# A change to a kernel

A Trainium2 kernel in raw Bass. Each change is traced through the code before it is run; then its result is given, and at the end why.

## The inputs

From the reference program:

~~~python
D_MODEL = 2048
BATCH = 1
SEQ = 256
DEPTH = 1
DEC_BATCH = 8
DEC_SEQ = 8
PAST_LEN = 256
PAGE_SIZE = 128
F32 = jnp.float32
N_META = 16
RMS_EPS = 1e-6
M_H = 4
M_DK = 128
M_DV = 256
M_CHUNK = 64
F_BIAS_INIT = 3.0
A_H = 8
A_DH = 128
IDX_H = 16
IDX_D = 64
TOPK_MAX = 256
Q_BLOCK = 128
REL_BUCKETS = 32
REL_MAX_DIST = 128
PEER_H = 8
PEER_DQ = 256
N_KEYS = 128
N_EXPERTS = N_KEYS * N_KEYS
PEER_TOPK = 16
PEER_BLOCK = 128
IN_SPLITS = (M_H * M_DK, M_H * M_DK, M_H * M_DV, M_H * M_DV, M_H, M_H,
             A_H * A_DH, A_H * A_DH, A_H * A_DH, IDX_H * IDX_D, IDX_D, IDX_H)
P_IN = sum(IN_SPLITS)
MIX = M_H * M_DV + A_H * A_DH
kernel_name = 'mlstm_dsa_peer_hybrid_step'
_drawn_inputs = setup_inputs
def setup_inputs(seed: int = 0) -> dict:
    key = jax.random.key(seed)
    ks = jax.random.split(key, 24)
    n_pages = PAST_LEN // PAGE_SIZE
    n_used = DEC_BATCH * n_pages
    n_pool = n_used + max(1, n_used // 4)
    def nrm(k, shape, s):
        return jax.random.normal(k, shape, F32) * s
    page_table = jax.random.permutation(ks[8], n_pool)[:n_used].reshape(DEC_BATCH, n_pages).astype(jnp.int32)
    return {
        'x_prompt': nrm(ks[0], (BATCH, SEQ, D_MODEL), 1.0),
        'x_sample': nrm(ks[1], (DEC_BATCH, DEC_SEQ, D_MODEL), 1.0),
        'cache_k': nrm(ks[2], (DEPTH, n_pool, PAGE_SIZE, A_H, A_DH), 1.0),
        'cache_v': nrm(ks[3], (DEPTH, n_pool, PAGE_SIZE, A_H, A_DH), 1.0),
        'cache_kidx': nrm(ks[4], (DEPTH, n_pool, PAGE_SIZE, IDX_D), 1.0),
        'state_C': nrm(ks[5], (DEPTH, DEC_BATCH, M_H, M_DK, M_DV), 0.1),
        'state_n': nrm(ks[6], (DEPTH, DEC_BATCH, M_H, M_DK), 0.1),
        'state_m': nrm(ks[7], (DEPTH, DEC_BATCH, M_H), 1.0),
        'page_table': page_table,
        'meta_tokens': nrm(ks[9], (N_META, D_MODEL), 1.0),
        'rel_bias': nrm(ks[10], (REL_BUCKETS, A_H), 0.5),
        'final_norm_g': 1.0 + nrm(ks[11], (D_MODEL,), 0.02),
        'norm1_g': 1.0 + nrm(ks[12], (DEPTH, D_MODEL), 0.02),
        'w_in': nrm(ks[13], (DEPTH, D_MODEL, P_IN), D_MODEL ** -0.5),
        'b_i': nrm(ks[14], (DEPTH, M_H), 0.1),
        'b_f': F_BIAS_INIT + nrm(ks[15], (DEPTH, M_H), 0.1),
        'mh_norm_g': 1.0 + nrm(ks[16], (DEPTH, M_H * M_DV), 0.02),
        'w_out': nrm(ks[17], (DEPTH, MIX, D_MODEL), MIX ** -0.5),
        'norm2_g': 1.0 + nrm(ks[18], (DEPTH, D_MODEL), 0.02),
        'peer_wq': nrm(ks[19], (DEPTH, D_MODEL, PEER_H * PEER_DQ), D_MODEL ** -0.5),
        'peer_k1': nrm(ks[20], (DEPTH, PEER_H, N_KEYS, PEER_DQ // 2), (PEER_DQ // 2) ** -0.5),
        'peer_k2': nrm(ks[21], (DEPTH, PEER_H, N_KEYS, PEER_DQ // 2), (PEER_DQ // 2) ** -0.5),
        'peer_u': nrm(ks[22], (DEPTH, N_EXPERTS, D_MODEL), D_MODEL ** -0.5),
        'peer_v': nrm(ks[23], (DEPTH, N_EXPERTS, D_MODEL), PEER_H ** -0.5),
    }
def setup_inputs(seed=0):
    import zlib
    import numpy as np
    out = dict(_drawn_inputs(seed))
    spreads = {}
    factors = {'final_norm_g': 8.423, 'b_f': 8.0, 'mh_norm_g': 3.107, 'norm2_g': 3.274}
    for name, (base, spread) in spreads.items():
        noise = np.random.default_rng([zlib.crc32(name.encode()), seed]).standard_normal(out[name].shape)
        drawn = base * np.exp(spread * noise) if base else spread * noise
        out[name] = __import__('jax').numpy.asarray(drawn.astype(out[name].dtype))
    for name, factor in factors.items():
        out[name] = (out[name] * factor).astype(out[name].dtype)
    return out
~~~

## The kernel

This version passes the check below. Parts that the changes do not touch are left out, as marked.

~~~python
from contextlib import ExitStack
import numpy as np
import concourse.bass as bass
from concourse import mybir
ALU = mybir.AluOpType
ACT = mybir.ActivationFunctionType
F32 = mybir.dt.float32
I32 = mybir.dt.int32
U32 = mybir.dt.uint32
FR = mybir.dt.float32r
AX_X = mybir.AxisListType.X
P = 128
D = 2048
KC = D // P
META, SEQ, SB, ST = 16, 256, 8, 8
TP = META + SEQ
TS = SB * ST
T = TP + TS
N = SEQ + TS
MH, DK, DV = 4, 128, 256
AH, DH = 8, 128
IH, ID = 16, 64
TOPK_P = 64
PAST, PAGE = 256, 128
TOPK_S = (PAST + ST) // 4
KS = PAST + ST
# ... lines 27 to 30 left out
NEG = -1.0e30
GONE = -3.0e38
# ... lines 33 to 35 left out
J_MQ, J_MK, J_MV, J_MO, J_AQ, J_AK, J_AV, J_IQ = 0, 4, 8, 16, 24, 32, 40, 48
NJ = 56
# ... lines 38 to 59 left out
def constants():
# ... lines 61 to 76 left out
    out["same_t"] = (p % ST)[:, None] == np.tile(np.arange(ST), SB)[None]
    ht = np.arange(AH * ST)
# ... lines 79 to 83 left out
    at, packed, col = {}, [], 0
    for name, a in out.items():
        at[name] = (col, a.shape)
# ... lines 87 to 89 left out
def plan_jobs():
    jobs = []
# ... lines 92 to 95 left out
    jobs = [("natki",)]
    jobs += [("nat", i, q) for i in range(4) for q in range(7)]
# ... lines 98 to 117 stand in the diff
        for key, at_ in (("sL", q), ("sP", q - 1)):
            if 0 <= at_ < SB:
# ... lines 120 to 130 left out
    order, home, turn, used = {}, {}, {}, [0] * 8
    for n, (key, b) in enumerate(jobs):
# ... lines 133 to 135 left out
def build(nc, a, o, consts, const_at):
# ... lines 137 to 139 left out
    def at(name, offset, shape, dt=F32):
        return nc.alloc_sbuf_tensor_at(name, shape, dt, offset=base + offset, align_bytes=4)
# ... lines 142 to 146 left out
    TOTAL = sum(ROUNDS)
# ... lines 148 to 153 left out
    def tail_sync(sp, out):
        def half_read(r):
            part, row = r // (2 * KC), r % (2 * KC)
            key = ("wo", "wq")[part % 2]
# ... lines 158 to 162 left out
        def weight_rows(w, part, rows_=range(2 * KC)):
# ... lines 164 to 192 left out
    def tail_tensor(pe, open_bank, close, flip):
# ... lines 194 to 209 left out
        def product(part, lhs, beside):
            key = ("wo", "wq")[part % 2]
# ... lines 212 to 386 left out
    def tail_vector(dve, link):
# ... lines 388 to 445 left out
        def row_out(t):
# ... lines 447 to 450 left out
            for d in range(4):
                part = slice(512 * d, 512 * d + 512)
                ins = nc.vector.scalar_tensor_tensor(h1[t][0:w, part], accs[t][d][0:w, :], yst[0:w, 1:2], gf[0:w, part], ALU.mult, ALU.mult)
# ... lines 454 to 510 left out
        def beside():
            point[0] += 1
            last = min(rounds_by(point[0]), TOTAL)
# ... lines 514 to 536 left out
    with ctx:
        NC0 = 3 * P
        c0 = at("c0", 0, [P, NC0])
        ident, ones, iota = c0[:, 0:P], c0[:, P:2 * P], c0[:, 2 * P:3 * P]
# ... lines 541 to 544 left out
        PR = 29696
        CH = T * 4
        projT = at("projT", PR, [P, NJ, T])
        xnat = at("xnat", PR, [P, 3, D])
        WR = PR + NJ * CH
# ... lines 550 to 554 left out
        NR = WR + 33024 + KC * CH
        mv_nat = at("mv_nat", NR, [P, 4, MH, DV + 1])
        av_nat = at("av_nat", NR + 16448, [P, 4, AH * DH])
        mk_nat = at("mk_nat", WR + 16448, [P, 4, MH * DK])
# ... lines 559 to 566 left out
        def const(name):
            c, shape = const_at[name]
            return c1[0:shape[0], c - NC0:c - NC0 + shape[1]]
        C0 = [at(f"C0_{s}", WR + s * 8224, [P, SB, DV + 1]) for s in range(2)]
        rows = 20992
        mrow = at("mrow", rows, [MH, T])
        rrow = at("rrow", rows + CH, [MH, T])
        crow = at("crow", rows + 2 * CH, [MH, T])
        wrow = at("wrow", rows + 3 * CH, [MH, T])
        erow = at("erow", rows + 4 * CH, [MH, T])
        iwT = at("iwT", rows + 5 * CH, [IH, T])
# ... lines 578 to 585 left out
        ikT = at("ikT", NR + 38400, [P, T])
        bs_raw = at("bs_raw", NR + 39744, [AH * ST, KS])
        cc = WR + 31232
        ccol = at("ccol", cc, [P, 4, MH])
        ecol = at("ecol", cc + 64, [P, 3, MH])
        wcol = at("wcol", cc + 112, [P, 2, IH])
        n0 = at("n0", cc + 240, [P, SB, MH])
        abc = at("abc", cc + 368, [P, SB])
        st = at("st", cc + 400, [P, 8])
# ... lines 595 to 602 left out
        nout = at("nout", WR + 33024 + 20480, [SB * MH, P])
        ML = PR + J_MV * CH
        decay = at("decay", ML, [P, 3, SEQ])
        gated = at("gated", ML + 3072, [P, 3, SEQ])
        hnorm = [at(f"hnorm{s}", ML + 6144 + 1024 * s, [P, DV]) for s in range(2)]
        kw = at("kw", ML + 8192, [P, 3, DK])
        cout = at("cout", ML + 9728, [P, DV])
# ... lines 610 to 642 stand in the diff
        h1 = [at(f"h1_{n}", 8192 + 8192 * n, [P, D]) for n in range(3)]
        rows_in = [at(f"rows_in{n}", 32768 + 16384 * n, [P, 2 * D]) for n in range(NG)]
        diag = [at(f"diag{n}", 98304 + 512 * n, [P, P]) for n in range(ND)]
        wk = [at(f"wk{n}", 100352 + 4096 * n, [P, HD]) for n in range(NW)]
        TK = 124928
# ... lines 648 to 658 left out
        ssq = at("ssq", TK + 3040, [P, 4])
# ... lines 660 to 676 left out
        accs = [bank[4:8], bank[0:4], bank[4:8]]
        rb_dram = nc.dram_tensor("rb_dram", (AH, RW), F32).ap()
# ... lines 679 to 685 stand in the diff
            "decay_done", "kw_done", "hn", "ssq", "rms", "cout_sent", "c_in0", "c_in1", "c_sent0", "c_sent1",
            "qz_zero", "kwz_done", "natk_sent0", "natk_sent1", "out_sent", "row_sent", "relu_used", "logit_done",
# ... lines 688 to 695 left out
        def take(eng, key):
            eng.wait_ge(mm_ready, JOB[key] + 1)
            return bank[HOME[key]]
        def give(ins, key):
            return ins.then_inc(bank_free[HOME[key]], 1)
        def evacuated(eng, key):
            eng.wait_ge(bank_free[HOME[key]], TURN[key] + 1)
        def banks_idle(eng, key, which=range(8)):
# ... lines 704 to 713 left out
        scale_k = float(DK) ** -0.5
# ... lines 715 to 719 left out
        def _(sp):
# ... lines 721 to 779 left out
            for i, (_, w_) in enumerate(NAT):
                sp.dma_start(rows_out("kidx", i), nki[0:w_, i, :]).then_inc(S["ki_sent"], 16)
            for i, (_, w_) in enumerate(NAT):
                evacuated(sp, ("nat", i, 3))
                evacuated(sp, ("nat", i, 2))
                sp.dma_start(rows_out("v", i), av_nat[0:w_, i, :]).then_inc(S["v_sent"], 16)
# ... lines 786 to 789 left out
            def load_C(h):
                s = h % 2
                sp.dma_start(C0[s][:, :, 0:DV], a["state_C"][0][:, h].rearrange("b k v -> k b v")).then_inc(S[f"c_in{s}"], 16)
# ... lines 793 to 802 stand in the diff
                    sp.wait_ge(S[f"c_sent{s}"], 16 * (h // 2 + 1))
                    sp.wait_ge(S["nsa_done"], h + 1)
                    load_C(h + 2)
            sp.dma_start(o["m_prompt"][0].rearrange("a h -> h a"), mrow[:, TP - 1:TP], allow_slow_non_contiguous=True).then_inc(S["m_sent"], 16)
            sp.dma_start(o["m_sample"][0].rearrange("b h -> h b"),
                         mrow[:, TP:T].rearrange("h (b t) -> h b t", t=ST)[:, :, ST - 1], allow_slow_non_contiguous=True).then_inc(S["m_sent"], 16)
# ... lines 809 to 811 left out
            for s in range(2):
                sp.wait_ge(S[f"c_sent{s}"], 32)
                sp.wait_ge(S[f"natk_sent{s}"], 64)
            sp.wait_ge(S["cout_sent"], 64)
# ... lines 816 to 822 left out
            for b in range(SB):
                for g in range(2):
                    sp.dma_start(kiT[:, b, P * g:P * g + P], a["kidx_t"][page[2 * b + g]]).then_inc(S["ki_in"], 16)
            sp.wait_ge(S["m_sent"], 32)
# ... lines 827 to 843 left out
        def _(pe):
            def open_bank(key):
                if TURN[key]:
                    pe.wait_ge(bank_free[HOME[key]], TURN[key])
                return bank[HOME[key]]
            def close(mm):
                mm.then_inc(mm_ready, 1)
            def flip(out_, in_, rows):
                return pe.transpose(out_, in_, ident[0:rows, 0:rows])
# ... lines 853 to 860 left out
            def weight_tile(n):
                w, t0 = tile_width(n), tile_tokens(n)
# ... lines 863 to 866 left out
                if n >= 4:
                    name, count = evacuated_by(n - 4)
# ... lines 869 to 899 left out
            for n in range(TILES - 4, TILES):
                name, count = evacuated_by(n)
                pe.wait_ge(S[name], count)
# ... lines 903 to 921 left out
            for i in range(2):
                mm = flip(b[:, IH * i:IH * i + IH], iwT[:, META + P * i:META + P * i + P], IH)
# ... lines 924 to 936 stand in the diff
                        w = NAT[j][1]
                        evacuated(pe, ("mS", h, j))
# ... lines 939 to 941 left out
                pe.wait_ge(S["kw_done"], h + 1)
                for j in range(3):
# ... lines 944 to 992 stand in the diff
                        pe.wait_ge(S["prob_done"], k + 1)
# ... lines 994 to 999 stand in the diff
                        b = open_bank(("aO", i, h - 3))
                        evacuated(pe, ("aP", i, h - 3))
                        for j in range(3):
# ... lines 1003 to 1020 stand in the diff
                if q < SB:
                    b = open_bank(("sL", q))
# ... lines 1023 to 1025 left out
                    rows_ = b[0:AH * ST, 0:KS]
# ... lines 1027 to 1063 left out
        def _(act):
            steps = [0]
            def link(ins):
                steps[0] += 1
                ins.then_inc(S["act_step"], 1)
                act.wait_ge(S["act_step"], steps[0])
# ... lines 1070 to 1085 left out
            def tile_out(n):
                act.wait_ge(S["proj_mm"], n + 1)
                t0 = tile_tokens(n)
# ... lines 1089 to 1108 left out
            for n in range(TILES + 2):
# ... lines 1110 to 1117 left out
                elif n == 9:
                    act.wait_ge(S["rows_done"], 1)
                    nc.scalar.activation(erow[:], mrow[:], ACT.Exp, scale=-1.0)
                    nc.scalar.activation(wrow[:, TP:T], wrow[:, TP:T], ACT.Exp).then_inc(S["rows_exp"], 1)
                elif n == 30:
                    name, count = evacuated_by(J_MO + 2 + 5)
                    act.wait_ge(S[name], count)
# ... lines 1125 to 1129 left out
            for i, (_, w) in enumerate(NAT):
                for q in (2, 3, 4, 5):
                    if q >= 4 and i:
                        act.wait_ge(S[f"natk_sent{q % 2}"], 16 * i)
# ... lines 1134 to 1166 stand in the diff
                        nc.scalar.copy(probT[k % 2][:, 0:2, :], b[:, 0:2 * P].rearrange("p (n w) -> p n w", n=2))
                        give(nc.scalar.copy(probT[k % 2][0:META, 2, :], b[0:META, 2 * P:3 * P]), ("aP", i, h - 2))
# ... lines 1169 to 1177 stand in the diff
                    act.wait_ge(S["logitS_done"], q + 1)
                    nc.scalar.activation(logitS[q % 2][:], logitS[q % 2][:], ACT.Exp, bias=stS[:, q % 2:q % 2 + 1],
# ... lines 1180 to 1193 left out
        def _(pool):
            evacuated(pool, ("gcols",))
            pool.wait_ge(S["proj_mm"], TILES)
            nc.gpsimd.memset(mv_nat[:, :, :, DV:DV + 1], 1.0).then_inc(S["ones_set"], 1)
            evacuated(pool, ("nat", 3, 3))
            nc.gpsimd.memset(qz[:], 0.0).then_inc(S["qz_zero"], 1)
            evacuated(pool, ("nout",))
            nc.gpsimd.memset(wz[:], 0.0)
            nc.gpsimd.memset(iqz[:], 0.0).then_inc(S["iqz_zero"], 1)
            pool.wait_ge(S["iqz_zero"], 1)
            for n in range(2):
                rows_ = slice(ID * n, ID * n + ID)
                for c in range(IH // 2):
                    ins = nc.gpsimd.tensor_copy(iqz[rows_, :, (2 * c + n) * ST:(2 * c + n + 1) * ST],
                                                projT[rows_, J_IQ + c, TP:T].rearrange("p (b t) -> p b t", t=ST))
# ... lines 1209 to 1215 stand in the diff
            for h in range(AH):
                ins = nc.gpsimd.tensor_copy(qpad[:, :, (TS + ST) * h:(TS + ST) * h + ST], projT[:, J_AQ + h, TP:T].rearrange("p (b t) -> p b t", t=ST))
            ins.then_inc(S["qpad_done"], 1)
            for q in range(SB):
                if q >= 2:
                    take(pool, ("sL", q - 2))
                nc.gpsimd.tensor_copy(kT[q % 2][:, :, PAST:KS], projT[:, J_AK:J_AK + AH, TP + ST * q:TP + ST * q + ST]).then_inc(S["knew_done"], 1)
            tail_pool(pool)
        @block.vector
        def _(dve):
            steps = [0]
            def link(ins):
                steps[0] += 1
                ins.then_inc(S["vec_step"], 1)
                dve.wait_ge(S["vec_step"], steps[0])
            def mean(key, turn, width):
                b = take(dve, key)
                give(nc.vector.tensor_scalar(rnorm[:, 0:width], b[:, 0:width], 1.0 / D, EPS, ALU.mult, ALU.add), key)
                dve.wait_ge(S["rnorm_sqrt"], turn + 1)
                nc.vector.reciprocal(rnorm[:, 0:width], rnorm[:, 0:width]).then_inc(S["rnorm_done"], 1)
                dve.wait_ge(S["rnorm_done"], turn + 1)
# ... lines 1237 to 1242 left out
            def tile_out(n):
                dve.wait_ge(S["proj_mm"], n + 1)
                t0 = tile_tokens(n)
                nc.vector.tensor_copy(projT[:, n - 2, t0:T], bank[n % 4][:, t0:T]).then_inc(S["proj_hi"], 1)
            def gate_inputs():
# ... lines 1248 to 1250 left out
                nc.vector.tensor_scalar(mrow[:], b[32:32 + MH, 0:T], bf[:, 0:1], None, ALU.add).then_inc(S["gate_rows"], 1)
# ... lines 1252 to 1319 left out
            give(nc.vector.tensor_copy(wcol[:], b[:, 0:2 * IH].rearrange("p (i h) -> p i h", i=2)), ("wcol",))
            b = take(dve, ("n0",))
# ... lines 1322 to 1336 stand in the diff
                nc.vector.tensor_scalar(ht[0:rows_, :], ht[0:rows_, :], s0, None, ALU.mult).then_inc(S["hn"], 1)
            def mix_in(b, h, width, col, key):
                for c in range(2):
                    ins = nc.vector.scalar_tensor_tensor(mix[col // P][:, 2 * h + c, :], b[:, c * width:(c + 1) * width], gcol[:, 48 + 2 * h + c:49 + 2 * h + c],
                                                         projT[:, J_MO + 2 * h + c, META + col:META + col + width], ALU.mult, ALU.mult)
                give(ins, key)
            for n in range(2):
                dve.wait_ge(S[f"natk_sent{n}"], 64)
# ... lines 1345 to 1361 stand in the diff
                    give(nc.vector.scalar_tensor_tensor(gated[0:w, j, :], b[0:w, 0:SEQ], scale_k, decay[0:w, j, :], ALU.mult, ALU.mult), ("mS", h, j))
                for j in range(3):
# ... lines 1364 to 1429 stand in the diff
                        if k >= 3:
                            take(dve, ("aP", (k - 3) // AH, (k - 3) % AH))
# ... lines 1432 to 1455 stand in the diff
            left = TOPK_S
            while left > 0:
                link(nc.vector.max(top8S[:], scoreS[:]))
                if left < 8:
                    link(nc.vector.memset(top8S[:, left:8], GONE))
                link(nc.vector.match_replace(scoreS[:], top8S[:], scoreS[:], GONE))
# ... lines 1462 to 1467 stand in the diff
                        take(dve, ("sP", q - 2))
                    b = take(dve, ("sL", q))
                    give(nc.vector.scalar_tensor_tensor(logitS[q % 2][:], b[0:AH * ST, 0:KS], scale_a, biasS[:], ALU.mult, ALU.add), ("sL", q))
                    evacuated(dve, ("sL", q))
                    nc.vector.tensor_reduce(stS[:, q % 2:q % 2 + 1], logitS[q % 2][:], AX_X, ALU.max, negate=True).then_inc(S["logitS_done"], 1)
                if q:
# ... lines 1474 to 1477 left out
                    nc.vector.tensor_scalar(logitS[n % 2][:, 0:PAST], logitS[n % 2][:, 0:PAST], top8S[:, n % 2:n % 2 + 1], None, ALU.mult).then_inc(S["probS_done"], 1)
            b = take(dve, ("sQ",))
            for h in range(AH):
                ins = nc.vector.tensor_tensor(pzn[:, h, :].rearrange("p (n t) -> p n t", t=ST),
# ... lines 1482 to 1530 left out
~~~

## The check

Each version is built for the chip and then run in the instruction-level simulator with its race detector on. The run must end, and the outputs must be finite and agree with the reference within bounds. A version can fail by a data race, a semaphore race, a deadlock, NaN or inf, wrong values, a read of memory that it has not written, or a refusal by the build. The simulator fills memory that was never written with NaN and refuses most reads of bytes that still belong to an earlier tile.

## Change 1, to the kernel above

~~~diff
--- before.py
+++ after.py
@@ -98,20 +98,20 @@
     jobs += [("cols",), ("wcol",), ("n0",), ("bs",)]
     for h in range(MH):
         jobs += [("mR", h)] + [("mS", h, j) for j in range(3)]
-        jobs += [("mN", h, 0), ("mN", h, 1), ("mC", h)]
-        jobs += [("mT", h, 0), ("mT", h, 1)]
-    for h in range(MH):
-        jobs += [("sR", h), ("sW", h), ("sS", h), ("sN", h), ("sT", h)]
-        jobs += [("sC", h, b) for b in range(SB)]
+        jobs += [("sR", h), ("sW", h), ("sS", h)]
+        jobs += [("mN", h, 0), ("mN", h, 1), ("mC", h), ("sN", h), ("mT", h, 0), ("mT", h, 1)]
+        for b in range(SB):
+            jobs += [("sC", h, b), ("ix", *divmod(SB * h + b, IH))]
+        jobs += [("sT", h)]
     jobs += [("nout",)]
     for i in range(2):
-        jobs += [("ix", i, h) for h in range(IH)]
+        jobs += [("wrep",)] if i else []
         for h in range(AH + 3):
             jobs += [("aL", i, h)] if h < AH else []
+            jobs += [("sI", h)] if h < SB and i else []
             jobs += [("aP", i, h - 2)] if 2 <= h < AH + 2 else []
+            jobs += [("sScore",)] if h == AH and i else []
             jobs += [("aO", i, h - 3)] if h >= 3 else []
-    jobs += [("wrep",)]
-    jobs += [("sI", b) for b in range(SB)] + [("sScore",)]
     jobs = early + [(key, n % 8) for n, key in enumerate(jobs)]
     lane = 0
     for q in range(SB + 2):
@@ -610,33 +610,39 @@
         AV = PR + J_AV * CH
         qz = at("qz", AV, [P, SB * (TS + ST)])
         kwz = at("kwz", AV + 2304, [TS, SB, DK])
+        relu = [at(f"relu{s}", AV + 6400 + s * 1088, [P, TP]) for s in range(3)]
+        hnormS = at("hnormS", AV + 9664, [TS, DV])
+        decayS = at("decayS", WR + 54016, [TS, TS])
+        gatedS = at("gatedS", WR + 54272, [TS, TS])
+        TS0 = NR + 32832
+        score = at("score", TS0, [P, TP])
+        keep = [at(f"keep{i}", TS0 + 1088 * (i + 1), [P, TP]) for i in range(2)]
+        top8 = at("top8", TS0 + 3264, [P, 8])
+        sqS = at("sqS", TS0 + 3296, [TS, DV])
+        stM = at("stM", TS0 + 4320, [TS, 3])
         MX = WR + 33024
         natk = [at(f"natk{s}", MX + s * 2048, [P, 512]) for s in range(2)]
         nki = at("nki", MX + 8320, [P, 4, ID])
         bt = at("bt", 8192, [P, AH, BTW])
-        score = at("score", AV, [P, TP])
-        keep = at("keep", AV + 1088, [P, TP])
-        top8 = at("top8", AV + 2176, [P, 8])
-        relu = [at(f"relu{s}", AV + 2208 + s * 1088, [P, TP]) for s in range(3)]
         logit = [at(f"logit{s}", o_, [P, TP]) for s, o_ in enumerate((AV + 5472, AV + 6560, ML))]
         probT = [at(f"probT{s}", AV + 7648 + s * 1536, [P, 3, P]) for s in range(2)]
         SI = PR + 16384
         iqz = at("iqz", SI, [P, SB, P])
         kiT = at("kiT", SI + 4096, [P, SB, KS])
-        reluS = at("reluS", NR + 8448, [P, SB, KS])
+        reluS = at("reluS", WR, [P, SB, KS])
         wz = at("wz", SI + 12544, [P, SB * (TS + ST)])
         kT = [at(f"kT{s}", o_, [P, AH, KS]) for s, o_ in enumerate((NR, 124928))]
         pz = at("pz", NR + 16896, [P, 2, AH, 2 * TS - ST])
         vpage = [at(f"vpage{s}", PR + s * 8192, [P, 2, AH * DH]) for s in range(2)]
-        pzn = at("pzn", NR + 37000, [TS, AH, TS])
-        newS = at("newS", NR + 39048, [AH * ST, TS])
-        same8 = at("same8", NR + 39304, [TS, SB])
+        pzn = at("pzn", NR + 38400, [TS, AH, TS])
+        newS = at("newS", NR + 40448, [AH * ST, TS])
+        same8 = at("same8", NR + 40704, [TS, SB])
         qpad = at("qpad", AV, [P, SB, AH * (TS + ST)])
         SW = PR + J_AQ * CH
-        scoreS = at("scoreS", SW, [TS, KS])
-        keepS = at("keepS", SW + 1056, [TS, KS])
+        scoreS = at("scoreS", 134432, [TS, KS])
+        keepS = at("keepS", TS0 + 4352, [TS, KS])
         biasS = at("biasS", 133376, [AH * ST, KS])
-        top8S = at("top8S", SW + 3168, [TS, 8])
+        top8S = at("top8S", TS0 + 5408, [TS, 8])
         logitS = [at(f"logitS{s}", SW + 3200 + s * 1056, [AH * ST, KS]) for s in range(2)]
         stS = at("stS", SW + 5312, [AH * ST, 4])
         outS = at("outS", SW + 5344, [TS, AH * DH])
@@ -679,7 +685,7 @@
         bank_free = [sem(f"bank_free{i}") for i in range(8)]
         mm_ready = sem("mm_ready")
         S = {n: sem(n) for n in (
-            "const_in", "ki_sent", "v_sent", "m_sent", "nsa_done", "attn_done", "small_in", "x_in",
+            "const_in", "ki_sent", "v_sent", "m_sent", "nsa_done", "small_in", "x_in",
             "gate_rows", "bhot_in", "bt_in", "act_step", "vec_step", "square", "square_used",
             "rnorm_sqrt", "rnorm_done", "xn_done", "xnh_done", "xnl_done", "w_hi", "w_lo", "w_in0", "w_in1",
             "proj_mm", "proj_lo", "proj_hi", "gates", "gates_ln", "rows_done", "rows_exp", "ones_set",
@@ -793,10 +799,9 @@
             load_C(0)
             load_C(1)
             for h in range(MH):
+                s = h % 2
                 evacuated(sp, ("mC", h))
                 sp.dma_start(o["C_prompt"][0, 0, h], cout[:]).then_inc(S["cout_sent"], 16)
-            for h in range(MH):
-                s = h % 2
                 evacuated(sp, ("sC", h, SB - 1))
                 sp.dma_start(o["C_sample"][0][:, h].rearrange("b k v -> k b v"), C0[s][:, :, 0:DV]).then_inc(S[f"c_sent{s}"], 16)
                 if h + 2 < MH:
@@ -924,13 +929,23 @@
             close(mm)
             close(flip(open_bank(("n0",))[:, 0:SB * MH], nrow[:], SB * MH))
             close(pe.matmul(open_bank(("bs",))[0:AH * ST, 0:KS], const("flip_t"), bs_raw[:], start=True, stop=True))
+            def index_step(i, h):
+                e = ID * (h % 2)
+                t0 = META + P * i
+                b = open_bank(("ix", i, h))
+                close(pe.matmul(b[:, 0:TP], projT[e:e + ID, J_IQ + h // 2, t0:t0 + P], ikT[e:e + ID, 0:TP], start=True, stop=True))
             for h in range(MH):
+                s = h % 2
                 sel = const("head_row")[:, h * P:(h + 1) * P]
                 close(pe.matmul(open_bank(("mR", h))[:, 0:SEQ], sel, rrow[:, META:TP], start=True, stop=True))
                 for j in range(3):
                     c, w = NAT[j]
                     b = open_bank(("mS", h, j))
                     close(pe.matmul(b[0:w, 0:SEQ], projT[:, J_MK + h, c:c + w], projT[:, J_MQ + h, META:TP], start=True, stop=True))
+                close(pe.matmul(open_bank(("sR", h))[:, 0:TS], sel, rrow[:, TP:T], start=True, stop=True))
+                close(pe.matmul(open_bank(("sW", h))[:, 0:TS], sel, wrow[:, TP:T], start=True, stop=True))
+                b = open_bank(("sS", h))
+                close(pe.matmul(b[0:TS, 0:TS], projT[:, J_MK + h, TP:T], projT[:, J_MQ + h, TP:T], start=True, stop=True))
                 for i in range(2):
                     b = open_bank(("mN", h, i))
                     for j in range(2 + i):
@@ -944,49 +959,47 @@
                     w = NAT[j][1]
                     mm = pe.matmul(b[:, 0:DV + 1], kw[0:w, j, :], mv_nat[0:w, j, h, :], start=(j == 0), stop=(j == 2))
                 close(mm)
-                for i in range(2):
-                    b = open_bank(("mT", h, i))
-                    pe.wait_ge(S["hn"], 2 * h + i + 1)
-                    for c in range(2):
-                        mm = flip(b[:, c * P:(c + 1) * P], hnorm[i][:, c * P:(c + 1) * P], P)
-                    close(mm)
-            for h in range(MH):
-                s = h % 2
-                sel = const("head_row")[:, h * P:(h + 1) * P]
-                close(pe.matmul(open_bank(("sR", h))[:, 0:TS], sel, rrow[:, TP:T], start=True, stop=True))
-                close(pe.matmul(open_bank(("sW", h))[:, 0:TS], sel, wrow[:, TP:T], start=True, stop=True))
-                b = open_bank(("sS", h))
-                close(pe.matmul(b[0:TS, 0:TS], projT[:, J_MK + h, TP:T], projT[:, J_MQ + h, TP:T], start=True, stop=True))
                 b = open_bank(("sN", h))
                 pe.wait_ge(S[f"c_in{s}"], 16 * (h // 2 + 1))
                 evacuated(pe, ("sW", h))
                 for q in range(SB):
                     pe.matmul(b[0:TS, 0:DV + 1], qz[:, q * TS:(q + 1) * TS], C0[s][:, q, :], start=(q == 0), stop=False)
                 evacuated(pe, ("sS", h))
-                close(pe.matmul(b[0:TS, 0:DV + 1], gated[0:TS, 0, 0:TS], mv_nat[0:TS, 3, h, :], start=False, stop=True))
-                b = open_bank(("sT", h))
-                pe.wait_ge(S["hn"], 2 * MH + h + 1)
-                for c in range(2):
-                    mm = flip(b[:, c * TS:(c + 1) * TS], hnorm[0][0:TS, c * P:(c + 1) * P], TS)
-                close(mm)
+                close(pe.matmul(b[0:TS, 0:DV + 1], gatedS[:], mv_nat[0:TS, 3, h, :], start=False, stop=True))
+                for i in range(2):
+                    b = open_bank(("mT", h, i))
+                    pe.wait_ge(S["hn"], 3 * h + i + 1)
+                    for c in range(2):
+                        mm = flip(b[:, c * P:(c + 1) * P], hnorm[i][:, c * P:(c + 1) * P], P)
+                    close(mm)
                 for q in range(SB):
                     b = open_bank(("sC", h, q))
                     pe.wait_ge(S["kwz_done"], h + 1)
                     close(pe.matmul(b[:, 0:DV + 1], kwz[:, q, :], mv_nat[0:TS, 3, h, :], start=True, stop=True))
+                    index_step(*divmod(SB * h + q, IH))
+                b = open_bank(("sT", h))
+                pe.wait_ge(S["hn"], 3 * h + 3)
+                for c in range(2):
+                    mm = flip(b[:, c * TS:(c + 1) * TS], hnormS[:, c * P:(c + 1) * P], TS)
+                close(mm)
             b = open_bank(("nout",))
             pe.wait_ge(S["nsa_done"], MH)
             flip(b[0:MH, 0:P], npr[:], P)
             close(flip(b[0:SB * MH, P:2 * P], nsa[:], P))
             for i in range(2):
                 t0 = META + P * i
-                for h in range(IH):
-                    e = ID * (h % 2)
-                    b = open_bank(("ix", i, h))
-                    close(pe.matmul(b[:, 0:TP], projT[e:e + ID, J_IQ + h // 2, t0:t0 + P], ikT[e:e + ID, 0:TP], start=True, stop=True))
+                if i:
+                    close(pe.matmul(open_bank(("wrep",))[:, 0:TS], const("spread_h"), iwT[:, TP:T], start=True, stop=True))
                 for h in range(AH + 3):
                     if h < AH:
                         b = open_bank(("aL", i, h))
                         close(pe.matmul(b[:, 0:TP], projT[:, J_AQ + h, t0:t0 + P], projT[:, J_AK + h, 0:TP], start=True, stop=True))
+                    if h < SB and i:
+                        b = open_bank(("sI", h))
+                        if h == 0:
+                            pe.wait_ge(S["ki_in"], 16 * 2 * SB)
+                            pe.wait_ge(S["iqz_done"], 1)
+                        close(pe.matmul(b[:, 0:KS], iqz[:, h, :], kiT[:, h, :], start=True, stop=True))
                     if 2 <= h < AH + 2:
                         k = i * AH + h - 2
                         b = open_bank(("aP", i, h - 2))
@@ -994,6 +1007,13 @@
                         for j in range(3):
                             c, w = NAT[j]
                             mm = flip(b[0:w, j * P:(j + 1) * P], logit[k % 3][:, c:c + w], P)
+                        close(mm)
+                    if h == AH and i:
+                        b = open_bank(("sScore",))
+                        pe.wait_ge(S["wz_done"], 1)
+                        for q in range(SB):
+                            evacuated(pe, ("sI", q))
+                            mm = pe.matmul(b[0:TS, 0:KS], wz[:, q * TS:(q + 1) * TS], reluS[:, q, :], start=(q == 0), stop=(q == SB - 1))
                         close(mm)
                     if h >= 3:
                         k = i * AH + h - 3
@@ -1003,18 +1023,6 @@
                             w = NAT[j][1]
                             mm = pe.matmul(b[:, 0:P], av_nat[0:w, j, DH * (h - 3):DH * (h - 2)], probT[k % 2][0:w, j, :], start=(j == 0), stop=(j == 2))
                         close(mm)
-            close(pe.matmul(open_bank(("wrep",))[:, 0:TS], const("spread_h"), iwT[:, TP:T], start=True, stop=True))
-            pe.wait_ge(S["ki_in"], 16 * 2 * SB)
-            pe.wait_ge(S["iqz_done"], 1)
-            for q in range(SB):
-                close(pe.matmul(open_bank(("sI", q))[:, 0:KS], iqz[:, q, :], kiT[:, q, :], start=True, stop=True))
-            b = open_bank(("sScore",))
-            for q in range(SB):
-                if q == 0:
-                    pe.wait_ge(S["wz_done"], 1)
-                evacuated(pe, ("sI", q))
-                mm = pe.matmul(b[0:TS, 0:KS], wz[:, q * TS:(q + 1) * TS], reluS[:, q, :], start=(q == 0), stop=(q == SB - 1))
-            close(mm)
             outs = [open_bank(("sO", n)) for n in range(2)]
             pe.wait_ge(S["qpad_done"], 1)
             for q in range(SB + 2):
@@ -1134,33 +1142,38 @@
                     b = take(act, ("nat", i, q))
                     dst = av_nat[0:w, i, (q - 2) * 512:(q - 1) * 512] if q < 4 else natk[q % 2][0:w, :]
                     give(nc.scalar.copy(dst, b[0:w, :]), ("nat", i, q))
+            def index_relu(i, h):
+                k = i * IH + h
+                if k >= 3:
+                    act.wait_ge(S["relu_used"], k - 2)
+                b = take(act, ("ix", i, h))
+                give(nc.scalar.activation(relu[k % 3][:], b[:, 0:TP], ACT.Relu), ("ix", i, h))
             for h in range(MH):
                 evacuated(act, ("mR", h))
                 nc.scalar.activation(decay[:, 0:2, :], decay[:, 0:2, :], ACT.Exp)
                 nc.scalar.activation(decay[0:META, 2, :], decay[0:META, 2, :], ACT.Exp).then_inc(S["decay_done"], 1)
+                evacuated(act, ("sR", h))
+                nc.scalar.activation(decayS[:], decayS[:], ACT.Exp).then_inc(S["decay_done"], 1)
                 for i in range(2):
-                    act.wait_ge(S["ssq"], 2 * h + i + 1)
+                    act.wait_ge(S["ssq"], 3 * h + i + 1)
                     nc.scalar.activation(st[:, 4 + i:5 + i], st[:, 4 + i:5 + i], ACT.Sqrt).then_inc(S["rms"], 1)
-            for h in range(MH):
-                evacuated(act, ("sR", h))
-                nc.scalar.activation(decay[0:TS, 0, 0:TS], decay[0:TS, 0, 0:TS], ACT.Exp).then_inc(S["decay_done"], 1)
-                act.wait_ge(S["ssq"], 2 * MH + h + 1)
-                nc.scalar.activation(st[0:TS, 4:5], st[0:TS, 4:5], ACT.Sqrt).then_inc(S["rms"], 1)
+                act.wait_ge(S["ssq"], 3 * h + 3)
+                nc.scalar.activation(stM[:, 2:3], stM[:, 2:3], ACT.Sqrt).then_inc(S["rms"], 1)
+                for q in range(SB):
+                    index_relu(*divmod(SB * h + q, IH))
             for i in range(2):
-                for h in range(IH):
-                    k = i * IH + h
-                    if k >= 3:
-                        act.wait_ge(S["relu_used"], k - 2)
-                    b = take(act, ("ix", i, h))
-                    if k == 0:
-                        evacuated(act, ("nout",))
-                    give(nc.scalar.activation(relu[k % 3][:], b[:, 0:TP], ACT.Relu), ("ix", i, h))
                 for h in range(AH + 3):
                     if h < AH:
                         k = i * AH + h
                         act.wait_ge(S["logit_done"], k + 1)
                         nc.scalar.activation(logit[k % 3][:], logit[k % 3][:], ACT.Exp, bias=st[:, k % 2:k % 2 + 1],
                                              accum_out=st[:, 2 + k % 2:3 + k % 2]).then_inc(S["exp_done"], 1)
+                    if h < SB and i:
+                        b = take(act, ("sI", h))
+                        if h == 0:
+                            for s in range(2):
+                                act.wait_ge(S[f"c_sent{s}"], 32)
+                        give(nc.scalar.activation(reluS[:, h, :], b[:, 0:KS], ACT.Relu), ("sI", h))
                     if 2 <= h < AH + 2:
                         k = i * AH + h - 2
                         b = take(act, ("aP", i, h - 2))
@@ -1169,9 +1182,6 @@
                     if h >= 3:
                         b = take(act, ("aO", i, h - 3))
                         give(nc.scalar.copy(mix[i][:, AH + h - 3, :], b[:, 0:P]), ("aO", i, h - 3))
-            for q in range(SB):
-                b = take(act, ("sI", q))
-                give(nc.scalar.activation(reluS[:, q, :], b[:, 0:KS], ACT.Relu), ("sI", q))
             act.wait_ge(S["pz_zero"], 1)
             for q in range(SB + 1):
                 if q < SB:
@@ -1209,7 +1219,8 @@
                 ins.then_inc(S["iqz_half"], 1)
                 pool.wait_ge(S["iqz_half"], n + 1)
             nc.gpsimd.tensor_copy(kiT[:, :, PAST:KS], ikT[:, TP:T].rearrange("p (b t) -> p b t", t=ST)).then_inc(S["iqz_done"], 1)
-            pool.wait_ge(S["attn_done"], 1)
+            take(pool, ("aO", 1, AH - 1))
+            pool.wait_ge(S["v_sent"], 64)
             nc.gpsimd.memset(pz[:], 0.0).then_inc(S["pz_zero"], 1)
             nc.gpsimd.memset(qpad[:], 0.0).then_inc(S["qpad_zero"], 1)
             pool.wait_ge(S["qpad_zero"], 1)
@@ -1322,15 +1333,15 @@
             give(nc.vector.tensor_copy(n0[:], b[:, 0:SB * MH].rearrange("p (b h) -> p b h", b=SB)), ("n0",))
             b = take(dve, ("bs",))
             give(nc.vector.tensor_copy(biasS[:], b[0:AH * ST, 0:KS]), ("bs",))
-            def head_output(b, rows_, i, e, turn, key, ht):
-                s0, s1, s2 = (st[0:rows_, n + i:n + i + 1] for n in (0, 2, 4))
+            def head_output(b, rows_, cells, e, turn, key, ht, squares_):
+                s0, s1, s2 = cells
                 link(nc.vector.tensor_scalar(s1, b[0:rows_, DV:DV + 1], -1.0, None, ALU.mult))
                 link(nc.vector.tensor_tensor(s0, s1, b[0:rows_, DV:DV + 1], ALU.max))
                 link(nc.vector.tensor_tensor(s1, s0, e, ALU.max))
                 link(nc.vector.reciprocal(s0, s1))
                 give(nc.vector.tensor_scalar(ht[0:rows_, :], b[0:rows_, 0:DV], s0, None, ALU.mult), key)
                 evacuated(dve, key)
-                link(nc.vector.tensor_tensor_reduce(cout[0:rows_, :], ht[0:rows_, :], ht[0:rows_, :], 1.0, 0.0, ALU.mult, ALU.add, s2))
+                link(nc.vector.tensor_tensor_reduce(squares_[:], ht[0:rows_, :], ht[0:rows_, :], 1.0, 0.0, ALU.mult, ALU.add, s2))
                 nc.vector.tensor_scalar(s2, s2, 1.0 / DV, EPS, ALU.mult, ALU.add).then_inc(S["ssq"], 1)
                 dve.wait_ge(S["rms"], turn)
                 link(nc.vector.reciprocal(s0, s2))
@@ -1345,17 +1356,47 @@
             dve.wait_ge(S["ki_sent"], 64)
             dve.wait_ge(S["row_sent"], 16)
             dve.wait_ge(S["act_step"], 2)
+            dve.wait_ge(S["qz_zero"], 1)
             mask = const("decay_p")
+            n_block = lambda tile: tile[:].rearrange("p (b x) -> p b x", x=TS + ST)[:, :, 0:ST]
+            def index_sum(i, h):
+                evacuated(dve, ("ix", i, h))
+                k = i * IH + h
+                if h == 0:
+                    ins = nc.vector.tensor_scalar(score[:], relu[k % 3][:], wcol[:, i, 0:1], None, ALU.mult)
+                else:
+                    ins = nc.vector.scalar_tensor_tensor(score[:], relu[k % 3][:], wcol[:, i, h:h + 1], score[:], ALU.mult, ALU.add)
+                ins.then_inc(S["relu_used"], 1)
+                dve.wait_ge(S["relu_used"], k + 1)
+            def best_eights(i, count, first, last):
+                causal = const("causal_p")[:, i * TP:(i + 1) * TP]
+                if first:
+                    link(nc.vector.tensor_tensor(score[:], score[:], causal, ALU.add))
+                for _ in range(count):
+                    link(nc.vector.max(top8[:], score[:]))
+                    link(nc.vector.match_replace(score[:], top8[:], score[:], GONE))
+                if last:
+                    link(nc.vector.tensor_scalar(keep[i][:], score[:], -2.0e38, NEG, ALU.is_gt, ALU.mult))
+                    link(nc.vector.tensor_tensor(keep[i][:], keep[i][:], causal, ALU.add))
             for h in range(MH):
+                s = h % 2
                 b = take(dve, ("mR", h))
-                if h:
-                    take(dve, ("mC", h - 1))
                 for j in range(3):
                     w = NAT[j][1]
                     ins = nc.vector.scalar_tensor_tensor(decay[0:w, j, :], b[0:w, 0:SEQ], ccol[0:w, j, h:h + 1],
                                                          mask[0:w, j * SEQ:(j + 1) * SEQ], ALU.add, ALU.add)
                 give(ins, ("mR", h))
-                dve.wait_ge(S["decay_done"], h + 1)
+                b = take(dve, ("sR", h))
+                give(nc.vector.scalar_tensor_tensor(decayS[:], b[0:TS, 0:TS], ccol[0:TS, 3, h:h + 1], const("decay_s"), ALU.add, ALU.add), ("sR", h))
+                b = take(dve, ("sW", h))
+                nc.vector.tensor_copy(abc[:], b[:, 0:TS].rearrange("p (b t) -> p b t", t=ST)[:, :, ST - 1])
+                if h >= 2:
+                    dve.wait_ge(S[f"c_in{s}"], 16 * (h // 2 + 1))
+                nc.vector.tensor_copy(C0[s][:, :, DV], n0[:, :, h])
+                ins = nc.vector.tensor_tensor(n_block(qz), projT[:, J_MQ + h, TP:T].rearrange("p (b t) -> p b t", t=ST),
+                                              b[:, 0:TS].rearrange("p (b t) -> p b t", t=ST), ALU.mult)
+                give(ins, ("sW", h))
+                dve.wait_ge(S["decay_done"], 2 * h + 1)
                 for j in range(3):
                     w = NAT[j][1]
                     b = take(dve, ("mS", h, j))
@@ -1364,66 +1405,46 @@
                     w = NAT[j][1]
                     ins = nc.vector.tensor_scalar(kw[0:w, j, :], mk_nat[0:w, j, h * DK:(h + 1) * DK], decay[0:w, j, SEQ - 1:SEQ], None, ALU.mult)
                 ins.then_inc(S["kw_done"], 1)
+                dve.wait_ge(S["decay_done"], 2 * h + 2)
+                b = take(dve, ("sS", h))
+                give(nc.vector.scalar_tensor_tensor(gatedS[:], b[0:TS, 0:TS], scale_k, decayS[:], ALU.mult, ALU.mult), ("sS", h))
+                for q in range(SB):
+                    ins = nc.vector.tensor_scalar(kwz[:, q, :], mk_nat[0:TS, 3, h * DK:(h + 1) * DK],
+                                                  decayS[:, ST * q + ST - 1:ST * q + ST], None, ALU.mult)
+                ins.then_inc(S["kwz_done"], 1)
                 if h:
                     dve.wait_ge(S["cout_sent"], 16 * h)
                 for i in range(2):
                     b = take(dve, ("mN", h, i))
-                    head_output(b, P, i, ecol[:, i, h:h + 1], 2 * h + i + 1, ("mN", h, i), hnorm[i])
+                    head_output(b, P, [st[:, n + i:n + i + 1] for n in (0, 2, 4)], ecol[:, i, h:h + 1], 3 * h + i + 1, ("mN", h, i), hnorm[i], cout)
                 b = take(dve, ("mC", h))
                 link(nc.vector.tensor_copy(cout[:], b[:, 0:DV]))
                 give(nc.vector.tensor_copy(npr[:, h:h + 1], b[:, DV:DV + 1]), ("mC", h))
+                if h == 2:
+                    best_eights(0, TOPK_P // 8, True, True)
+                b = take(dve, ("sN", h))
+                head_output(b, TS, [stM[:, n:n + 1] for n in range(3)], ecol[0:TS, 2, h:h + 1], 3 * h + 3, ("sN", h), hnormS, sqS)
                 for i in range(2):
                     mix_in(take(dve, ("mT", h, i)), h, P, P * i, ("mT", h, i))
-            dve.wait_ge(S["cout_sent"], 16 * MH)
-            dve.wait_ge(S["qz_zero"], 1)
-            n_block = lambda tile: tile[:].rearrange("p (b x) -> p b x", x=TS + ST)[:, :, 0:ST]
-            for h in range(MH):
-                s = h % 2
-                b = take(dve, ("sR", h))
-                give(nc.vector.scalar_tensor_tensor(decay[0:TS, 0, 0:TS], b[0:TS, 0:TS], ccol[0:TS, 3, h:h + 1], const("decay_s"), ALU.add, ALU.add), ("sR", h))
-                b = take(dve, ("sW", h))
-                nc.vector.tensor_copy(abc[:], b[:, 0:TS].rearrange("p (b t) -> p b t", t=ST)[:, :, ST - 1])
-                if h >= 2:
-                    dve.wait_ge(S[f"c_in{s}"], 16 * (h // 2 + 1))
-                nc.vector.tensor_copy(C0[s][:, :, DV], n0[:, :, h])
-                ins = nc.vector.tensor_tensor(n_block(qz), projT[:, J_MQ + h, TP:T].rearrange("p (b t) -> p b t", t=ST),
-                                              b[:, 0:TS].rearrange("p (b t) -> p b t", t=ST), ALU.mult)
-                give(ins, ("sW", h))
-                dve.wait_ge(S["decay_done"], MH + h + 1)
-                b = take(dve, ("sS", h))
-                give(nc.vector.scalar_tensor_tensor(gated[0:TS, 0, 0:TS], b[0:TS, 0:TS], scale_k, decay[0:TS, 0, 0:TS], ALU.mult, ALU.mult), ("sS", h))
-                for q in range(SB):
-                    ins = nc.vector.tensor_scalar(kwz[:, q, :], mk_nat[0:TS, 3, h * DK:(h + 1) * DK],
-                                                  decay[0:TS, 0, ST * q + ST - 1:ST * q + ST], None, ALU.mult)
-                ins.then_inc(S["kwz_done"], 1)
-                b = take(dve, ("sN", h))
-                head_output(b, TS, 0, ecol[0:TS, 2, h:h + 1], 2 * MH + h + 1, ("sN", h), hnorm[0])
-                mix_in(take(dve, ("sT", h)), h, TS, SEQ, ("sT", h))
                 for q in range(SB):
                     b = take(dve, ("sC", h, q))
                     give(nc.vector.scalar_tensor_tensor(C0[s][:, q, :], C0[s][:, q, :], abc[:, q:q + 1], b[:, 0:DV + 1], ALU.mult, ALU.add), ("sC", h, q))
+                    index_sum(*divmod(SB * h + q, IH))
                 evacuated(dve, ("sC", h, SB - 1))
                 nc.vector.tensor_copy(nsa[:].rearrange("p (b h) -> p b h", b=SB)[:, :, h], C0[s][:, :, DV]).then_inc(S["nsa_done"], 1)
+                mix_in(take(dve, ("sT", h)), h, TS, SEQ, ("sT", h))
+            dve.wait_ge(S["cout_sent"], 16 * MH)
             b = take(dve, ("nout",))
             nc.vector.tensor_copy(nrow[0:MH, :], b[0:MH, 0:P])
             give(nc.vector.tensor_copy(nout[:], b[0:SB * MH, P:2 * P]), ("nout",))
             for i in range(2):
-                for h in range(IH):
-                    evacuated(dve, ("ix", i, h))
-                    k = i * IH + h
-                    if h == 0:
-                        ins = nc.vector.tensor_scalar(score[:], relu[k % 3][:], wcol[:, i, 0:1], None, ALU.mult)
-                    else:
-                        ins = nc.vector.scalar_tensor_tensor(score[:], relu[k % 3][:], wcol[:, i, h:h + 1], score[:], ALU.mult, ALU.add)
-                    ins.then_inc(S["relu_used"], 1)
-                    dve.wait_ge(S["relu_used"], k + 1)
-                causal = const("causal_p")[:, i * TP:(i + 1) * TP]
-                link(nc.vector.tensor_tensor(score[:], score[:], causal, ALU.add))
-                for _ in range(TOPK_P // 8):
-                    link(nc.vector.max(top8[:], score[:]))
-                    link(nc.vector.match_replace(score[:], top8[:], score[:], GONE))
-                link(nc.vector.tensor_scalar(keep[:], score[:], -2.0e38, NEG, ALU.is_gt, ALU.mult))
-                link(nc.vector.tensor_tensor(keep[:], keep[:], causal, ALU.add))
+                if i:
+                    dve.wait_ge(S["iqz_zero"], 1)
+                    b = take(dve, ("wrep",))
+                    give(nc.vector.tensor_tensor(n_block(wz), b[:, 0:TS].rearrange("p (b t) -> p b t", t=ST),
+                                                 const("same_t").rearrange("p (b t) -> p b t", t=ST), ALU.mult), ("wrep",))
+                    evacuated(dve, ("wrep",))
+                    dve.sem_inc(S["wz_done"], 1)
                 for h in range(AH + 1):
                     if h < AH:
                         k = i * AH + h
@@ -1432,24 +1453,15 @@
                         b = take(dve, ("aL", i, h))
                         give(nc.vector.scalar_tensor_tensor(logit[k % 3][:], b[:, 0:TP], scale_a, bt[:, h, P - P * i:P - P * i + TP], ALU.mult, ALU.add), ("aL", i, h))
                         evacuated(dve, ("aL", i, h))
-                        link(nc.vector.tensor_tensor(logit[k % 3][:], logit[k % 3][:], keep[:], ALU.add))
+                        link(nc.vector.tensor_tensor(logit[k % 3][:], logit[k % 3][:], keep[i][:], ALU.add))
                         nc.vector.tensor_reduce(st[:, k % 2:k % 2 + 1], logit[k % 3][:], AX_X, ALU.max, negate=True).then_inc(S["logit_done"], 1)
+                        if i == 0:
+                            best_eights(1, 1, h == 0, h == AH - 1)
                     if h:
                         k = i * AH + h - 1
                         dve.wait_ge(S["exp_done"], k + 1)
                         link(nc.vector.reciprocal(st[:, 4 + k % 2:5 + k % 2], st[:, 2 + k % 2:3 + k % 2]))
                         nc.vector.tensor_scalar(logit[k % 3][:], logit[k % 3][:], st[:, 4 + k % 2:5 + k % 2], None, ALU.mult).then_inc(S["prob_done"], 1)
-            dve.wait_ge(S["iqz_zero"], 1)
-            b = take(dve, ("wrep",))
-            give(nc.vector.tensor_tensor(n_block(wz), b[:, 0:TS].rearrange("p (b t) -> p b t", t=ST),
-                                         const("same_t").rearrange("p (b t) -> p b t", t=ST), ALU.mult), ("wrep",))
-            take(dve, ("aO", 1, AH - 1))
-            evacuated(dve, ("wrep",))
-            dve.sem_inc(S["wz_done"], 1)
-            dve.sem_inc(S["attn_done"], 1)
-            dve.wait_ge(S["v_sent"], 64)
-            dve.wait_ge(S["qpad_done"], 1)
-            link(nc.vector.tensor_reduce(same8[:], ident[0:TS, 0:TS].rearrange("p (b t) -> p b t", t=ST), AX_X, ALU.add))
             b = take(dve, ("sScore",))
             give(nc.vector.tensor_tensor(scoreS[:], b[0:TS, 0:KS], const("causal_s"), ALU.add), ("sScore",))
             evacuated(dve, ("sScore",))
@@ -1462,6 +1474,8 @@
                 left -= 8
             link(nc.vector.tensor_scalar(keepS[:], scoreS[:], -2.0e38, NEG, ALU.is_gt, ALU.mult))
             nc.vector.tensor_tensor(keepS[:], keepS[:], const("causal_s"), ALU.add).then_inc(S["keepS_done"], 1)
+            dve.wait_ge(S["qpad_done"], 1)
+            link(nc.vector.tensor_reduce(same8[:], ident[0:TS, 0:TS].rearrange("p (b t) -> p b t", t=ST), AX_X, ALU.add))
             for q in range(SB + 1):
                 if q < SB:
                     if q >= 2:
~~~

### Trace

1. The hunks, in order.
- `plan_jobs`: per head mR, mS×3, sR, sW, sS, mN×2, mC, sN, mT×2, eight (sC, ix) pairs, sT; wrep, sI and sScore move into i = 1.
- Addresses: relu and hnormS in AV; decayS and gatedS below NR; score, keep[2], top8, sqS, stM, keepS, top8S from TS0; reluS at WR; scoreS at 134432; pzn, newS, same8 from NR+38400.
- Semaphores: `attn_done` goes.
- SP: the C_prompt and C_sample loops merge.
- PE: mLSTM halves merge with the index matmuls; sI and sScore move into attention.
- ACT: same merge, with a `c_sent` wait before reluS.
- Pool: `attn_done` becomes a take of aO(1,7) plus `v_sent`.
- DVE: merged loop, `best_eights`, wrep at i = 1, same8 later.

2. Addresses. CH = 336·4 = 1344, WR = 104960, NR = 159488, AV = 29696+40·1344 = 83456, with 10752 bytes to IQ. qz takes 0..2304, kwz 2304..6400, relu 6400..9664, hnormS 9664..10688. They are disjoint. Attention's logit and probT reuse AV+5472..10720. `logit[0]` is first written after DVE has taken every sC (kwz read) and done every index_sum (relu read). `probT[1]` over hnormS is written only after PE has passed sT, by the in-order aP take. No live overlap.

3. TS0 = NR+32832 is the end of av_nat (16448+16384). score ends at +1088, keep +3264, top8 +3296, sqS +4320, stM +4332, keepS 4352..5408, top8S +5440, which is NR+38272, below ikT. pzn spans NR+38400..40448 over ikT, newS and same8 end at 40736 over bs_raw. ikT's printed readers (PE ix, Pool's kiT copy) precede sScore through `iqz_done`; bs_raw's reader is closed by DVE's bs take. decayS and gatedS fill WR+54016..54528, ending exactly at NR and starting where nout ends (53504+512). scoreS is 134432..135488, after biasS and below cc = 136192. Tenants in the omitted allocation lines cannot be checked.

4. Do job order and PE order agree? PE issues mR, mS, sR, sW, sS, mN, mC, sN, mT, (sC, ix)×8, sT: the same 30. For i = 1: wrep, then aL, sI, aP, sScore at h = 8, aO: the same. `take` therefore counts correctly.

5. Deadlock by banks. A job waits for the job eight earlier. mN1 (8) needs mR, sC0 (13) needs sW, ix0 needs sS, sC1 needs mN0, ix2 needs sN, sC3 needs mT0. DVE frees all of these before its first sC. The next mR (30) needs ix4 (22), freed by ACT. In i = 1 with four jobs per trip, sI(h) needs sI(h-2), freed in ACT's trip h-2. aL(3) needs wrep, freed by DVE before its loop. The chain moves.

6. Counts per head. hn, ssq and rms rise three times: mN0, mN1, sN; waits are 3h+1, 3h+2, 3h+3 on PE, ACT and DVE. For h = 0: 1, 2, 3; for h = 3: 10, 11, 12. decay_done rises twice; DVE waits 2h+1 and 2h+2. ACT's decayS exp needs sR evacuated, which DVE does before waiting 2h+1. Consistent.

7. SP merge. DVE at h waits `cout_sent` 16h, issued in SP trip h-1. At h = 2 it waits `c_in0` 32; `load_C(2)` is issued in SP trip 0 after `nsa_done` 1. Trip h-1 never needs DVE's head h. No cycle.

8. index work. k = 8h+q gives i = 0 for heads 0 and 1. `best_eights(0, 8, True, True)` runs at h = 2 after mC and before k = 16 overwrites score. For i = 1, eight single rounds run under attention heads 0..7 with first at 0 and last at 7, so keep[1] exists before i = 1. relu slots: ACT waits k-2, the DVE use of k-3. Selection arithmetic is unchanged.

9. Was ACT's old nout wait needed? It guarded kwz under relu; relu is now apart. ACT has itself taken nat(3,3), so PE's reads of AV are over. DVE waits `qz_zero`, which now precedes all qz writes.

10. reluS at WR, 8448 bytes, covers C0_0 and part of C0_1. ACT waits both `c_sent` at 32. The nsa copy also reads C0; PE waited `nsa_done` 4 before nout, ahead of sI(0). Both readers are ordered.

11. kiT and iqz lie in MV/MO tiles; mix_in still reads the MO tiles. mix_in for sT(3) now follows sC(3,7). Pool waits nout, given after it. SP's kiT loads show waits on c_sent, natk_sent and cout_sent; the line that would wait for nout is not printed. PE needs `ki_in` 256 earlier too; an omitted SP wait on attention would block it, and no printed line shows one.

12. Removed `attn_done`. Pool's take of aO(1,7) implies PE finished every logit and probT read and the av_nat reads of the aO jobs; `v_sent` 64 covers the output DMAs under pz. DVE and ACT accesses of logit precede via prob_done, and ACT's probT writes via aP's evacuation. qpad spans AV..101888 over J_IQ; its readers are finished. DVE's dropped `v_sent` wait guards nothing now, as pzn lies past av_nat. logitS over J_AQ still follows `qpad_done`, and scoreS, written before it, has left SW.

13. Same-engine reads on DVE. `C0[s][:, :, DV]` at h = 0 now reads n0 with no link since n0's copy; sW's bank predecessor is wcol, one job short of n0. Is it too close? After n0 come the bias copy, three decay ops, the decayS op and the abc copy. The Trainium skill reports the stale read for consecutive ops, removed by one intervening op. That is a measurement about the chip, and how the race detector treats it is not shown. ccol is read soon after its own copy at mR, but its copy line is omitted, so it neither confirms nor refutes. This stays an open risk.

14. Operands. gatedS [64,64] and mv_nat rows start at partition 0; index operands sit at 0 or 64 on both sides; reduction output `squares_[:]` has P rows for cout and 64 for sqS, matching `rows_`. C0's single-column and PSUM inputs are as in the moved code. `evacuated(pe, ("sI", q))` precedes each sScore matmul, whose bank stays separate from aO's.

15. Weighing. No printed line produces a fault. The riskiest new access is reluS over C0, closed by ACT's `c_sent` waits and PE's `nsa_done` wait. Remaining doubts are n0's unlinked read, SP's unseen wait before kiT, and unseen tenants of TS0. The forecast is that the check is passed.

Verdict before the run: it passes the check (chance of passing: 70 in 100).

### Result

The version failed with a data race.

~~~text
RaceCondition: Single-core race (core 0)
READ(n0_94) without proper synchronization with prior op WRITE(n0_94) which is DVE instruction #185, but this READ is only synchronized with DVE instructions through #184.
Prior Instruction I-11046 : DVE TensorCopy wait:S[mm_ready]>=56 out=[dt.float32@n0_94_set:[[32, 128], [1, 32]]] in=[dt.float32@bank7_set:[[512, 128], [1, 32]]]  update:S[bank_free7]++1
Current Instruction I-11063 : DVE TensorCopy out=[dt.float32@C0_0_74_set+256:[[2056, 128], [257, 8]]] in=[dt.float32@n0_94_set:[[32, 128], [4, 8]]] 
~~~

## Trying a fix

Step 13 found this fault as its open risk. The message's writer, #185 (I-11046), fills n0 from bank7 and is the n0 copy. The reader, I-11063, is `C0[s][:, :, DV]` at h = 0, synchronized only through #184, the wcol copy behind sW's bank. DVE must wait for n0's own evacuation; intervening operations supply none.

~~~diff
--- before.py
+++ after.py
@@ -1358,4 +1358,5 @@
             dve.wait_ge(S["act_step"], 2)
             dve.wait_ge(S["qz_zero"], 1)
+            evacuated(dve, ("n0",))
             mask = const("decay_p")
             n_block = lambda tile: tile[:].rearrange("p (b x) -> p b x", x=TS + ST)[:, :, 0:ST]
~~~

The wait counts the increment that the n0 copy itself makes on bank_free7, so every later n0 read is ordered behind #185. The next increment on that bank comes from sS, whose PE write waits for the same count, so neither a semaphore race nor a deadlock is added. No address changes. What could still show is a fault this one hid: an unseen tenant at TS0, or SP's unprinted wait before the kiT loads. Chance of passing: 75 in 100.

The patched version passed the check.

The pass confirms that the one wait gives the needed order; it shows nothing of a chip, where the patched version was not run. The wait is on the producer's own completion, so it cures the fault. Placed before the loop, it also holds back head 0's decay operations, which do not read `n0`. The merged order stays, and the printed lines show no second place to mend.

## Why change 1 failed

For this checker, a DVE read of bytes that an earlier DVE instruction wrote needs a wait or an explicit drain that proves that write complete; queue order alone does not count. The rule comes from the message, and `link` in the code follows it.

Before the change, the read stood after the whole prompt loop. There the take of mC for head 0, eight jobs after n0, already proved the copy, and `link` waits followed.

On a chip, the Trainium skill measured stale same-engine reads between consecutive DVE ops, removed by one intervening op. Six stand between here, so that measurement points to the checker alone objecting; this pair was not run there.

The trace in hindsight. Step 13 had the pair and the count, then set them against a chip measurement and left the checker's rule open. The printed code suggested the strict rule: `link` increments `vec_step` and waits on it between dependent DVE ops, and `index_sum` waits on its own `relu_used`. Such waits would be idle if queue order counted as synchronization.

Step 15, "No printed line produces a fault", is therefore false, and 70 was too high with this pair left unordered. Its other doubts, SP's unseen wait before kiT and the unseen tenants of TS0, produced no failure in the patched version's run.

Step 5 also overstates "sI(h) needs sI(h-2)". With wrep as job 0 of i = 1, sI(3) is job 9 and follows aL(0), and sI(4) is job 13 and follows aL(2). The relation holds only from sI(5), job 17, after sI(3), job 9. The finding of no deadlock is unaffected.

To carry over. When a DVE read is moved ahead of a long loop, recount which wait now proves its same-engine producer complete, including proofs through bank reuse. A proof one job short leaves a race for this checker, however many DVE ops lie between.
